# A change to a kernel

A Trainium2 kernel in raw Bass for eight cores. Each change is traced through the code before it is run; then its result is given, and at the end why.

## The inputs

From the reference program:

~~~python
D_MODEL = 2048
BATCH = 8
SEQ = 2048
DEPTH = 4
CHUNK = 64
QBLK = 128
EPS = 1e-6
A_HEADS = 8
A_NOPE = 128
A_ROPE = 64
A_VDIM = 128
A_QLORA = 512
A_KVLORA = 256
ROPE_THETA = 10000.0
B_HEADS = 8
B_HDIM = 128
B_PREV = 8
B_BAND = (B_PREV + 1) * CHUNK
REL_CLIP = 128
SG_WIDTH = D_MODEL
SG_GROUPS = 8
SG_LEN = 128
A_WIDTH = A_HEADS * A_VDIM
B_WIDTH = B_HEADS * B_HDIM
AB_WIDTH = A_WIDTH + B_WIDTH
AB_IN = A_QLORA + A_KVLORA + A_ROPE + 3 * B_WIDTH + AB_WIDTH
N_EVEN = (DEPTH + 1) // 2
N_ODD = DEPTH // 2
kernel_name = "hybrid_mla_bandattn_gmlp_sandwich_adaln"
def setup_inputs(seed: int = 0) -> dict:
    key = jax.random.key(seed)
    ks = jax.random.split(key, 20)
    f32 = jnp.float32
    nrm = lambda k, shp, s: jax.random.normal(k, shp, f32) * s
    return {
        "x": nrm(ks[0], (BATCH, SEQ, D_MODEL), 1.0),
        "c": nrm(ks[1], (BATCH, D_MODEL), 1.0),
        "w_mod": nrm(ks[2], (DEPTH, D_MODEL, 3 * D_MODEL), 0.5 * D_MODEL ** -0.5),
        "b_mod": nrm(ks[3], (DEPTH, 3 * D_MODEL), 0.01),
        "g_pre": 1.0 + nrm(ks[4], (DEPTH, D_MODEL), 0.05),
        "g_post": 1.0 + nrm(ks[5], (DEPTH, D_MODEL), 0.05),
        "ab_w_in": nrm(ks[6], (N_EVEN, D_MODEL, AB_IN), D_MODEL ** -0.5),
        "a_g_q": 1.0 + nrm(ks[7], (N_EVEN, A_QLORA), 0.05),
        "a_w_uq": nrm(ks[8], (N_EVEN, A_QLORA, A_HEADS * (A_NOPE + A_ROPE)), A_QLORA ** -0.5),
        "a_g_kv": 1.0 + nrm(ks[9], (N_EVEN, A_KVLORA), 0.05),
        "a_w_ukv": nrm(ks[10], (N_EVEN, A_KVLORA, A_HEADS * (A_NOPE + A_VDIM)), A_KVLORA ** -0.5),
        "b_rel_bias": nrm(ks[11], (N_EVEN, B_HEADS, 2 * REL_CLIP + 1), 0.5),
        "ab_w_out": nrm(ks[12], (N_EVEN, AB_WIDTH, D_MODEL), AB_WIDTH ** -0.5),
        "sg_w_in": nrm(ks[13], (N_ODD, D_MODEL, 3 * SG_WIDTH), D_MODEL ** -0.5),
        "sg_ln_g": 1.0 + nrm(ks[14], (N_ODD, SG_WIDTH), 0.05),
        "sg_ln_b": nrm(ks[15], (N_ODD, SG_WIDTH), 0.01),
        "sg_w_s": nrm(ks[16], (N_ODD, SG_GROUPS, SG_LEN, SG_LEN), 0.5 * SG_LEN ** -0.5),
        "sg_b_s": 1.0 + nrm(ks[17], (N_ODD, SG_GROUPS, SG_LEN), 0.05),
        "sg_w_out": nrm(ks[18], (N_ODD, SG_WIDTH, D_MODEL), SG_WIDTH ** -0.5),
    }
~~~

## The kernel

This version passes the check below. Parts that the changes do not touch are left out, as marked.

~~~python
import numpy as np
from contextlib import ExitStack
import concourse.bass as bass
import concourse.mybir as mybir
from concourse.bass_utils import run_bass_kernel_spmd
F32 = mybir.dt.float32
BF16 = mybir.dt.bfloat16
AF = mybir.ActivationFunctionType
ALU = mybir.AluOpType
S = 2048
D = 2048
DEPTH = 4
EPS = 1e-6
NEG = -30000.0
T16 = range(16)
NRING = 16
class Marks:
    def __init__(self):
        self.places = {}
        self.counting = True
    def put(self, key, name, value):
        if not self.counting:
            assert self.places[key] == (name, value), key
        else:
            assert key not in self.places, key
            self.places[key] = (name, value)
    def at(self, *key):
        if self.counting:
            return ("pe", 0)
        return self.places[key]
class Blank:
    def matmul(self, *a, **k):
        return self
# ... lines 34 to 37 left out
    def __init__(self, e, name, sems, marks):
        self.e = e
        self.name = name
        self.sems = sems
        self.marks = marks
        self.n = 0
        self.passed = {}
        self.dmas = 0
        self.landed = [0] * NRING
    def wait_ge(self, name, value):
        if value > self.passed.get(name, 0):
            self.passed[name] = value
            self.e.wait_ge(self.sems[name], value)
    def own(self):
        self.wait_ge(self.name, self.n)
    def done(self, ins, *key):
        ins.then_inc(self.sems[self.name], 1)
        self.n += 1
        if key:
            self.marks.put(key, self.name, self.n)
    def dma(self, o, i, *key, transpose=False):
        slot = self.dmas % NRING
        self.dmas += 1
        name = "%s_dma%d" % (self.name, slot)
        self.wait_ge(name, self.landed[slot])
        self.landed[slot] += 16
        if transpose:
            self.e.dma_start_transpose(out=o, in_=i).then_inc(self.sems[name], 16)
        else:
            self.e.dma_start(out=o, in_=i).then_inc(self.sems[name], 16)
        self.marks.put(key, name, self.landed[slot])
class Banks:
    def __init__(self):
        self.emptied = [None] * 8
        self.turn = 0
    def take(self, b, *event):
        before = self.emptied[b]
        self.emptied[b] = event
        return before
    def next(self):
        b = self.turn % 8
        self.turn += 1
        return b
VS = 130
QB, KB, VB, TBB, PTB, STG, TANH = 0, 8, 16, 26, 30, 38, 41
CKV2 = 26
ROPE_C = [3, 5, 7, 9]
LA = 3
# ... lines 86 to 101 left out
def make_jobs():
    jobs = []
    for n in range(16):
        for g in range(4):
            tl = head_tiles(n, g)
            ends = [max(k for k, e in enumerate(tl) if e[1] < 128 * j + 128 and e[2] > 128 * j) for j in range(4)]
            for idx, one in enumerate(tl):
                jobs.append((n, g, idx, [j for j in range(4) if ends[j] == idx], one))
    return jobs
MOD_BEFORE = {(0, 0): (0, 1), (0, 2): (0, 0), (1, 1): (0, 2), (1, 2): (1, 1), (1, 0): (1, 2), (2, 1): (1, 0),
              (2, 0): (2, 1), (2, 2): (2, 0), (3, 1): (2, 2), (3, 2): (3, 1), (3, 0): (3, 2)}
JOBS = make_jobs()
PV_END = len(JOBS) - 1
def in_y(n):
    return n >= 8 and (n - 8) % 4 < 2
class Plan:
    def __init__(self):
        self.steps = []
        self.banks = Banks()
        self.stat = 0
        self.mixy = {}
        self.modend = None
        self.build()
    def add(self, *step):
        self.steps.append(step)
    def st(self):
        self.stat += 1
        return 8 * ((self.stat - 1) % 8)
# ... lines 130 to 175 left out
        def scale(t):
            if t not in scaled:
                scaled.add(t)
                self.add("h0scale", t, self.st())
# ... lines 180 to 191 left out
    def modmm(self, m, buf, grow, b):
        before = self.banks.take(b, "modsum", *m)
        self.add("modmm", *m, buf, grow, b, before)
        if m[2] == 7 and grow == 42:
            self.modend = m
    def modfin(self):
        if self.modend:
            self.add("modfin", *self.modend, 42)
            self.modend = None
    def cq(self, l, t, hr, yr, late):
        b = self.banks.next()
        before = self.banks.take(b, "cq_n", l, t)
        self.add("cq", l, t, hr, yr, b, before, self.st(), late)
    def ckv_pass(self, l, hr, yr, behind):
        self.add("ckvset", l, yr)
        for t in range(16):
            b = self.banks.next()
            before = self.banks.take(b, "ckv_n", l, t)
            self.add("ckv", l, t, hr, yr, b, before, self.st())
            b = self.banks.next()
            before = self.banks.take(b, "qr_m2", l, t)
            self.add("qr", l, t, yr, b, before)
            behind(t)
    def even(self, l, hr, mods):
        yr = 1 - hr
        banks = self.banks
        n_a = len(mods) - 8
        state = {"busy": None, "load": 0, "mm": 0, "cur": -1}
        line = []
        def falloc():
            if not line:
                return banks.next()
            b = next(b for b in line if b != state["busy"])
            line.remove(b)
            line.append(b)
            return b
        def group(kind, n, x, count, cost):
            one = {"kind": kind, "n": n, "x": x, "count": count}
            return [(one, k, cost) for k in range(count)]
        def run(item):
            one, k, _ = item
            if one["kind"] == "load":
                if one["x"] < 4:
                    self.add("woutload", l, one["x"], hr)
                else:
                    self.add("wvload", l + 1, 0, hr)
                return
            if k == 0:
                one["b"] = falloc()
                state["busy"] = one["b"]
                one["before"] = banks.take(one["b"], "evac", l, one["kind"], one["n"], one["x"])
            self.add("fill", l, one, k, hr, yr)
            if k == one["count"] - 1:
                self.add("evac", l, one, yr)
                state["busy"] = None
                if line:
                    line.remove(one["b"])
                    line.append(one["b"])
        def gate(n, tg):
            return group("gate", n, tg, 64, 0.26)
        def qk(n, kind, tg):
            return group(kind, n, tg, 16 if n >= 8 else 4 if kind == "q" else 2, 1.0)
        def va(n, tg):
            return group("va", n, tg, 8, 0.26)
        def vb(p, t2):
            return group("vb", p, t2, 32, 0.51)
        def qkv_a(n):
            return [qk(n, "q", tg) for tg in range(4)] + [qk(n, "k", tg) for tg in range(4)] + [va(n, tg) for tg in range(4)]
        def fills(n):
# ... lines 261 to 284 left out
                    out += f
            if n == 13:
                for tg in range(4):
                    out += gate(14, tg)
                return out + [({"kind": "load", "x": 0}, 0, 0.0)]
            return out + gate(n + 1, 0)
        def mbuf(k):
            return ("W", 0, 8 * (k % 2)) if k < n_a else ("G", yr, 12)
        def m_load():
            k = state["load"]
            state["load"] += 1
            if k < 2:
                after = ("qrT", l, 15)
            elif k < n_a:
                after = ("modmm", *mods[k - 2])
            elif k == n_a:
                after = ("fill", l, "q", 7, 3)
            else:
                after = ("modmm", *mods[k - 1])
            self.add("modload", *mods[k], mbuf(k), after)
        def m_mm():
            k = state["mm"]
            state["mm"] += 1
            assert k >= n_a or state["cur"] < 6
            self.modmm(mods[k], mbuf(k), 30, falloc())
# ... lines 310 to 326 left out
        def behind(t):
            now = []
            if t in (7, 11):
                now = qk(0, "q", t // 4 - 1)
            elif t in (9, 13):
                now = qk(0, "k", t // 4 - 2) + va(0, t // 4 - 2)
            for f in now:
                run(f)
        self.add("ldw", l, 0, yr)
        self.add("ldg", l, 0)
        self.add("ldw", l, 1, yr)
        self.ckv_pass(l, hr, yr, behind)
        for k in range(2):
            m_load()
        self.add("ones", l, 0, yr)
        self.add("ones", l, 1, yr)
        for f in gate(0, 0) + qk(0, "q", 2) + qk(0, "q", 3) + gate(0, 1) + qk(0, "k", 2) + va(0, 2) + gate(0, 2) + qk(0, "k", 3) + va(0, 3) + gate(0, 3):
            run(f)
        line += [0, 1, 2, 6, 7]
        fl = []
        tot = em = 0.0
        hj = 0
        nj = len(JOBS)
        n_head = [40] * 8 + [28] * 8
        pc = {"n": 0, "s": 0}
        ob = {}
        left = {(n, g, j) for n in range(16) for g in range(4) for j in range(4)}
        pvs = []
        for x in range(nj):
            if True:
                n = JOBS[x][0]
                if n != state["cur"]:
                    while fl:
                        run(fl.pop(0))
                    state["cur"] = n
                    hj = 0
# ... lines 363 to 438 left out
        self.banks.turn = 0
    def odd(self, l, hr, mods, final):
        yr = 1 - hr
        banks = self.banks
# ... lines 443 to 445 left out
        def tmp(*event):
            k = tmps["n"] % 3
            tmps["n"] += 1
            before = tmp_free[k]
            tmp_free[k] = event
            return k, before
        def vtile(cg, t):
            b = banks.next()
            before = banks.take(b, "v_stat", l, cg, t)
            k, free = tmp("v_row", l, cg, t)
            self.add("vtile", l, cg, t, hr, b, before, k, free, self.st() if cg == 3 else 0)
        def vload(t):
            self.add("vload", l, t)
        def vnorm(t):
            self.add("vnorm", l, t)
        def mix(t):
            for q in range(4):
                b = banks.next()
                before = banks.take(b, "mix", l, t, q)
                fcs = range(4 * q, 4 * q + 4)
                late = [fc for fc in fcs if (fc, t // 4) in ug]
                k = free = None
                if late:
                    k, free = tmp("mixy", l, t, q)
                    self.mixy[(l, t, q)] = True
                self.add("mix", l, t, q, yr, b, before, late, k, free)
            sv.add(t)
        def unit(fc, tg):
            bg = banks.next()
            bu = banks.next()
            bg_before = banks.take(bg, "silu", l, fc, tg)
            bu_before = banks.take(bu, "unit", l, fc, tg)
            k, free = tmp("unit", l, fc, tg)
            nd = sum(1 for t in range(4 * tg, 4 * tg + 4) if t in sv)
            self.add("unit", l, fc, tg, hr, yr, bg, bg_before, bu, bu_before, k, free, nd)
            ug.add((fc, tg))
        def next_weights(p):
            if p + 1 < 4:
                self.add("wvload", l, p + 1, yr)
            elif p + 1 < 12:
                self.add("pairload", l, p + 1 - 4)
        def m_load(p):
            k = state["load"]
            state["load"] += 1
            a = (16 * ((p + 1) % 2) if p else 0) + 8 * (state["pl"] % 2)
            state["pl"] += 1
            state["buf"].append(a)
            if p == 0:
                after = ("hT", l, 15) if state["pl"] < 3 else ("modmm", *mods[k - 2])
            elif p == 1:
                after = ("modmm", *mods[k - 2])
            elif p < 5:
                after = ("vtile", l, p - 1, 15)
            else:
                after = ("unit_u", l, 2 * (p - 5) + 1, 3)
            self.add("modload", *mods[k], ("W", 0, a), after)
        def m_mm():
            k = state["mm"]
            state["mm"] += 1
            self.modmm(mods[k], ("W", 0, state["buf"].pop(0)), 42, banks.next())
        state = {"load": 0, "mm": 0, "mix": 0, "pl": 0, "buf": []}
        per = [2, 4, 2, 2, 2, 2, 2, 2, 2, 2, 2, 0] if mods else [0] * 12
        def mm_steps(p):
            if p < 2:
                return ((13, 15), (4, 5, 9, 10))[p]
            return (5, 7) if p < 4 else (2, 3)
        def one_mix():
            if state["mix"] < 16:
                t = state["mix"]
                if t + 1 < 16:
                    vnorm(t + 1)
                mix(t)
                if t + 2 < 16:
                    vload(t + 2)
                state["mix"] += 1
# ... lines 521 to 571 left out
def build():
    nc = bass.Bass("TRN2", target_bir_lowering=False)
    def din(name, shape, dt=F32):
        return nc.dram_tensor(name, list(shape), dt, kind="ExternalInput").ap()
    def dscr(name, shape, dt):
        return nc.dram_tensor(name, list(shape), dt).ap()
    x_in = din("x", [S, D])
    ccol = din("ccol", [128, 16])
    w_mod = din("w_mod", [4, D, 6144])
    b_mod = din("b_mod", [4, 6144])
    g_pre = din("g_pre", [4, D])
    g_post = din("g_post", [4, D])
    ab_w_in = din("ab_w_in", [2, D, 5952])
    a_g_q = din("a_g_q", [2, 512])
    a_w_uq = din("a_w_uq", [2, 512, 1536])
    a_g_kv = din("a_g_kv", [2, 256])
    a_w_ukv = din("a_w_ukv", [2, 256, 2048])
    tb43 = din("tb43", [2, 8, 128, 384])
    crep = din("crep", [128, 16])
    ab_w_out = din("ab_w_out", [2, D, D])
    sg_w_in = din("sg_w_in", [2, D, 6144])
    lng_col = din("lng_col", [128, 32])
    lnb_col = din("lnb_col", [128, 32])
    sg_w_s = din("sg_w_s", [2, 8, 128, 128])
    sg_b_s = din("sg_b_s", [2, 1024])
    sg_w_out = din("sg_w_out", [2, D, D])
    ropec = din("ropec", [128, 1024])
    ropes = din("ropes", [128, 1024])
    out = nc.dram_tensor("out", [S, D], F32, kind="ExternalOutput").ap()
    XS = [dscr("XA", [S, D], F32), dscr("XB", [S, D], F32)]
    X_OUT = [XS[1], XS[0], XS[1], out]
    X_IN = [x_in, XS[1], XS[0], XS[1]]
    MODROW = dscr("MODROW", [4, 3, D], F32)
    VR = dscr("VR", [S, D], F32)
    es = ExitStack()
    with es:
        def sb(name, shape, dt):
            return es.enter_context(nc.sbuf_tensor(name, list(shape), dt))
        RG = [sb("RG0", [128, 32768], BF16), sb("RG1", [128, 32768 + 64], BF16)]
        G = [RG[r][:, 0:32768].rearrange("p (k t) -> p k t", t=2048) for r in range(2)]
        W = sb("W", [128, 16384], BF16)
        R = sb("R", [128, 11 * 2048], BF16)
        PS = es.enter_context(nc.psum_tensor("PS", [128, 4096], F32))
        csrep = sb("csrep", [128, 16], BF16)
        acc = sb("acc", [128, 512], F32)
        mrow = sb("mrow", [128, 192], BF16)
        mone = sb("mone", [128, 64], BF16)
        st = sb("st", [128, 64], F32)
        st2 = sb("st2", [128, 32], F32)
        crep_t = sb("crep_t", [128, 16], F32)
        ccol_t = sb("ccol_t", [128, 16], F32)
        sems = {n: es.enter_context(nc.semaphore(n + "_done")) for n in ("pe", "act", "dve", "pool")}
        for n in ("sp", "pool"):
            for k in range(NRING):
                sems["%s_dma%d" % (n, k)] = es.enter_context(nc.semaphore("%s_dma%d" % (n, k)))
        marks = Marks()
        at = marks.at
        plan = Plan()
        steps = plan.steps
        def Rb(a, n):
            return R[:, a * 512:(a + n) * 512]
        def Rf(a, n):
            return Rb(a, n).bitcast(F32)
        def Wb(a, n):
            return W[:, a * 512:(a + n) * 512]
        def Wf(a, n):
            return Wb(a, n).bitcast(F32)
        def bank(b):
            return PS[:, b * 512:(b + 1) * 512]
        def tile(t):
            return slice(t * 128, (t + 1) * 128)
        def tgs(tg):
            return slice(tg * 512, (tg + 1) * 512)
        def strip_rows(v):
            return v.rearrange("(j c) -> j c", c=512).unsqueeze(1).to_broadcast([4, 32, 512])
        def rep_row(v):
            return v.unsqueeze(0).to_broadcast([128, v.shape[0]])
        def kcols(v, c):
            return v.rearrange("p (k c) -> p k c", c=c)
        def krows(src):
            return src.rearrange("(k p) c -> p k c", p=128)
        def mod_view(buf):
            kind, a, k = buf
            return Wb(k, 8) if kind == "W" else RG[a][:, k * 2048:(k + 2) * 2048]
        def x0_view(t):
            k = (6, 7, 0, 1)[t] if t < 4 else 2 + t % 4
            return RG[1][:, k * 4096:(k + 1) * 4096].bitcast(F32)
        def ht0_view(t):
            return (Rb(24, 4), Wb(16, 4), Wb(20, 4))[t % 3]
        def x_view(l, t):
            return (Rf(24, 8), Rf(32, 8), Wf(16 if l % 2 else 0, 8))[(t + 2) % 3]
        def ht_view(l, t):
            return (Rb(40, 4), Wb(24 if l % 2 else 8, 4))[t % 2]
        def cq_stage(t, yr):
            k = t % 6
            return G[yr][:, 1 + k // 3, (k % 3) * 512:(k % 3 + 1) * 512]
        def v_view(n, yr):
            x = n % 2
            if in_y(n):
                c = 14 * 2048 + x * 16 * VS
                return RG[yr][:, c:c + 16 * VS].rearrange("p (t d) -> p t d", d=VS)
            u = (VB + 5 * x) * 512
            return R[:, u:u + 16 * VS].rearrange("p (t d) -> p t d", d=VS)
        def qb(n):
            return Rb(QB + 4 * (n % 2), 4)
        def kb(n):
            return Rb(KB + 4 * (n % 2), 4)
        def ptb(x):
            return Rb(PTB + x % 8, 1)
        def gate_w(n):
            return kcols(Wb(16 + 4 * (n % 2) if n < 15 else 0, 4), 128)
        def qk_w(n, kind):
            if n < 8:
                a = 24 + 2 * (n % 2)
                return kcols(Wb(a, 1), 128) if kind == "q" else kcols(Wb(a + 1, 1), 256)[:, :, 0:128]
            return kcols(Wb(4 * (n % 2) + (0 if kind == "q" else 8), 4), 128)
        def va_w(n):
            return kcols(Wb(25 + 2 * (n % 2), 1), 256)[:, :, 128:256]
        def wv_view(cg, yr):
            return kcols(Wb(16 * (cg % 2), 16), 512) if cg else G[yr][:, :, 0:512]
        def rope_cos(t):
            return Rf(12, 4)[:, t * 64:(t + 1) * 64]
        def rope_sin(t):
            return Rf(21, 4)[:, t * 64:(t + 1) * 64]
        def rope_m1(t, yr):
            return G[yr][:, 6, (t % 2) * 1024:(t % 2 + 1) * 1024].bitcast(F32)
        def rope_m2(t):
            return Rf(4 + 2 * (t % 2), 2)
        def pair_views(pr):
            a = 16 * (pr % 2)
            return kcols(Wb(a, 8), 256), kcols(Wb(a + 8, 8), 256)
        BST = Rf(6, 2)
        E = Rf(32, 8).rearrange("p (c i) -> p c i", i=128)
# ... lines 705 to 708 left out
        def pe_program(q):
            e = q.e
            for step in steps:
                kind = step[0]
                if kind == "modmm":
                    l, k, s, buf, _, b, before = step[1:]
                    q.wait_ge(*at("csrep"))
                    q.wait_ge(*at("modload", l, k, s))
                    if before:
                        q.wait_ge(*at(*before))
# ... lines 719 to 725 left out
                elif kind == "cq":
# ... lines 727 to 731 left out
                    for kc in range(16):
                        wv = Rb(28 + kc, 1) if l == 0 else G[yr][:, kc, 1536:2048]
                        ins = e.matmul(bank(b), G[hr][:, kc, tile(t)], wv, start=kc == 0, stop=kc == 15)
                    q.done(ins, "cq", l, t)
                elif kind == "ckv":
                    l, t, hr, yr, b, before, _ = step[1:]
                    q.wait_ge(*at("wckv", l))
                    q.wait_ge(*at(*before))
                    for kc in range(16):
                        ins = e.matmul(bank(b)[:, 0:320], G[hr][:, kc, tile(t)], Wb(0, 10)[:, kc * 320:(kc + 1) * 320], start=kc == 0, stop=kc == 15)
                    q.done(ins, "ckv", l, t)
                elif kind == "qr":
                    l, t, yr, b, before = step[1:]
                    q.wait_ge(*at("cqT", l, t))
                    q.wait_ge(*at(*before))
                    for kc in range(4):
                        q.wait_ge(*at("wuqr", l, kc))
                        ins = e.matmul(bank(b), G[yr][:, 12 + kc, tile(t)], Wb(12 + kc, 1), start=kc == 0, stop=kc == 3)
                    q.done(ins, "qr", l, t)
                elif kind == "fill":
                    l, one, k, hr, yr = step[1:]
                    what, n, x, b = one["kind"], one["n"], one["x"], one["b"]
                    H, Y = G[hr], G[yr]
                    if k == 0:
                        q.wait_ge(*at(*one["before"]))
                    if what == "gate":
                        if k == 0:
                            q.wait_ge(*at("ldg", l, n))
                        j, kc = k // 16, k % 16
                        ins = e.matmul(bank(b)[:, j * 128:(j + 1) * 128], H[:, kc, tile(4 * x + j)], gate_w(n)[:, kc, :], start=kc == 0, stop=kc == 15)
                    elif what in ("q", "k"):
                        if k == 0:
# ... lines 764 to 771 left out
                        else:
                            if k == 0:
                                for t in range(4 * x, 4 * x + 4):
                                    q.wait_ge(*at("ckvT", l, t, 0))
                                    q.wait_ge(*at("ckvT", l, t, 1))
                            rhs = Y[:, 8, tgs(x)] if k == 0 else Rb(CKV2, 4)[:, tgs(x)]
                        ins = e.matmul(bank(b), qk_w(n, what)[:, k, :], rhs, start=k == 0, stop=k == one["count"] - 1)
                    elif what == "va":
                        if k == 0:
                            q.wait_ge(*at("ldw", l, n, "k"))
                            for t in range(4 * x, 4 * x + 4):
                                q.wait_ge(*at("ckvT", l, t, 0))
                                q.wait_ge(*at("ckvT", l, t, 1))
                        j, kc = k // 2, k % 2
                        t = 4 * x + j
# ... lines 787 to 795 left out
                elif kind == "score":
                    l, x, b, before, yr = step[1:]
                    n, g, idx, ends, (kt, c0, c1, how) = JOBS[x]
                    Y = G[yr]
                    q.wait_ge(*at("consts"))
                    q.wait_ge(*at(*before))
                    q.wait_ge(*at("evac", l, "q", n, g))
# ... lines 803 to 805 left out
                    if n < 8:
                        rc, kc = ROPE_C[n // 2], 10 + n % 2
                        q.wait_ge(*at("krT", l, kt))
                        for t in range(4 * g, 4 * g + 4):
                            q.wait_ge(*at("qrT", l, t))
                        e.matmul(ps, kb(n)[:, tile(kt)], qb(n)[:, qs], start=True, stop=False)
                        if how == "d":
# ... lines 813 to 820 left out
                elif kind == "pv":
# ... lines 822 to 828 left out
                    if n < 8:
                        q.wait_ge(*at("evac", l, "va", n, kt // 4))
                    else:
                        q.wait_ge(*at("evac", l, "vb", (n - 8) // 2, kt // 2))
# ... lines 833 to 894 left out
        def act_program(q):
            e = q.e
            def root(c, n, *key):
                q.own()
                q.done(e.activation(out=st[:, c + 1:c + 2], in_=st[:, c:c + 1], func=AF.Sqrt, bias=EPS, scale=1.0 / n), *key)
            for step in steps:
# ... lines 901 to 911 left out
                elif kind == "cq":
# ... lines 913 to 916 left out
                    elif l == 0:
                        q.wait_ge(*at("h0", 2 + t // 3))
                    q.done(e.activation(out=cq_stage(t, yr), in_=bank(b), func=AF.Square, accum_out=st[:, c:c + 1]))
                    root(c, 512, "cq_root", l, t)
                elif kind == "ckv":
                    l, t, hr, yr, b, _, c = step[1:]
                    tmp = G[yr][:, 4, (t % 4) * 512:(t % 4 + 1) * 512].bitcast(F32)
                    q.wait_ge(*at("ckv", l, t))
                    if t >= 4:
                        q.wait_ge(*at("ckv_n", l, t - 4))
                    q.done(e.activation(out=tmp[:, 0:256], in_=bank(b)[:, 0:256], func=AF.Square, accum_out=st[:, c:c + 1]))
                    root(c, 256, "ckv_root", l, t)
                elif kind == "evac":
                    l, one, yr = step[1:]
                    what, n, x, b = one["kind"], one["n"], one["x"], one["b"]
                    if what == "q":
                        continue
                    q.wait_ge(*at("fill", l, what, n, x))
                    if n == 1 and what in ("k", "va"):
                        q.wait_ge(*at("qr_m2", l, 15))
                    if what == "gate":
                        if n or x:
                            q.wait_ge(*at("evac", l, "gate", n - (x == 0), (x - 1) % 4))
                        q.done(e.activation(out=Rf(TANH, 2), in_=bank(b), func=AF.Tanh, scale=0.5), "tanh", l, n, x)
                    elif what == "k":
                        q.done(e.activation(out=kb(n)[:, tgs(x)], in_=bank(b), func=AF.Copy), "evac", l, what, n, x)
                    elif what == "va":
                        q.done(e.activation(out=v_view(n, yr)[:, 4 * x:4 * x + 4, 0:128], in_=bank(b).rearrange("p (j d) -> p j d", d=128), func=AF.Copy),
                               "evac", l, what, n, x)
                    else:
# ... lines 947 to 1003 left out
        def dve_program(q):
            e = q.e
            def recip(c, n=1):
                q.done(e.reciprocal(st[:, c + 2:c + 3], st[:, c + 1:c + 2]))
                q.own()
            for step in steps:
# ... lines 1010 to 1082 left out
                elif kind == "ckv":
# ... lines 1084 to 1092 left out
                    if t >= 4:
                        q.wait_ge(*at("ckvT", l, t - 4, 0))
                        q.wait_ge(*at("ckvT", l, t - 4, 1))
                        q.wait_ge(*at("krT", l, t - 4))
                    q.done(e.tensor_tensor(tmp[:, 0:64], kr, rope_cos(t), ALU.mult))
                    q.done(e.tensor_tensor(tmp[:, 64:128].rearrange("p (a c) -> p a c", c=32), kr.rearrange("p (a c) -> p a c", c=32)[:, ::-1, :],
# ... lines 1099 to 1101 left out
                    q.done(e.tensor_tensor(sg[:, 448:512], tmp[:, 0:64], tmp[:, 64:128], ALU.add), "kr_rot", l, t)
                    q.wait_ge(*at("gkv", l))
                    q.done(e.scalar_tensor_tensor(sg[:, 0:256], bank(b)[:, 0:256], st[:, c + 2:c + 3], Wf(30, 1), ALU.mult, ALU.mult), "ckv_n", l, t)
                elif kind == "qr":
                    l, t, yr, b, _ = step[1:]
                    m1, m2 = rope_m1(t, yr), rope_m2(t)
                    q.wait_ge(*at("qr", l, t))
                    if t >= 2:
                        q.wait_ge(*at("qr_rot", l, t - 2))
                    q.done(e.tensor_tensor(m1.rearrange("p (h c) -> p h c", c=64), bank(b).rearrange("p (h c) -> p h c", c=64),
                                           rope_cos(t).unsqueeze(1).to_broadcast([128, 8, 64]), ALU.mult))
# ... lines 1113 to 1129 left out
                elif kind == "evac":
# ... lines 1131 to 1135 left out
                    elif what == "q":
                        q.wait_ge(*at("fill", l, what, n, x))
                        if n == 1:
                            q.wait_ge(*at("qr_rot", l, 15))
                        q.done(e.tensor_copy(qb(n)[:, tgs(x)], bank(b)), "evac", l, what, n, x)
                    elif what == "vb":
# ... lines 1142 to 1246 left out
                            q.done(ins)
                elif kind == "unit":
                    l, fc, tg, hr, yr, bg, _, bu, _, k, free, nd = step[1:]
                    q.wait_ge(*at("silu", l, fc, tg))
                    q.wait_ge(*at("unit_u", l, fc, tg))
                    if nd:
                        q.wait_ge(*at("unit_sv", l, fc, tg))
                    q.done(e.tensor_tensor(G[yr][:, fc, tgs(tg)], bank(bu), Rf(2 * k, 2), ALU.mult), "unit", l, fc, tg)
        def pool_program(q):
            e = q.e
            for step in steps:
                kind = step[0]
                if kind == "modload":
                    l, k, s, buf, after = step[1:]
                    if after:
                        q.wait_ge(*at(*after))
                        if after[0] == "qrT":
                            q.wait_ge(*at("krT", after[1], 15))
                            q.wait_ge(*at("ckvT", after[1], 15, 0))
                            q.wait_ge(*at("ckvT", after[1], 15, 1))
                        if after[0] == "hT":
                            q.wait_ge(*at("xstore", l - 2, 15))
                    q.dma(kcols(mod_view(buf), 2048), krows(w_mod[l, s * 256:(s + 1) * 256, k * 2048:(k + 1) * 2048]), "modload", l, k, s)
                elif kind == "wcq":
                    l, hr = step[1:]
                    if l == 0:
                        q.dma(kcols(Rb(28, 16), 512), krows(ab_w_in[0, :, 0:512]), "wcq", 0)
                    else:
                        q.wait_ge(*at("unit_u", l - 1, 15, 3))
                        q.dma(G[hr][:, :, 1536:2048], krows(ab_w_in[l // 2, :, 0:512]), "wcq", l)
                elif kind == "rest":
                    l = step[1]
# ... lines 1279 to 1281 left out
                    for kc in range(4):
                        q.dma(kcols(Wb(12 + kc, 1), 64), a_w_uq[l // 2, kc * 128:(kc + 1) * 128, :].rearrange("p (h c) -> p h c", c=192)[:, :, 128:192], "wuqr", l, kc)
                elif kind == "qr":
                    l, t, yr, b, _ = step[1:]
                    k = t % 4
                    m1, m2 = rope_m1(t, yr), rope_m2(t)
                    q.wait_ge(*at("qr_m2", l, t))
                    if t >= 4:
                        q.wait_ge(*at("qrT", l, t - 4))
                    else:
                        for u in (9, 10, 11, 15):
                            q.wait_ge(*at("cqT", l, u))
                    q.done(e.tensor_tensor(G[yr][:, 2, k * 512:(k + 1) * 512], m1, m2, ALU.add), "qr_rot", l, t)
                elif kind == "ldw":
                    l, n, yr = step[1:]
                    i = l // 2
                    if n < 8:
                        a = 24 + 2 * (n % 2)
                        if n >= 2:
                            q.wait_ge(*at("fill", l, "va", n - 2, 3))
                        elif l == 0:
                            q.wait_ge(*at("modrow", 0, 1))
# ... lines 1304 to 1317 left out
                elif kind == "ldg":
# ... lines 1319 to 1321 left out
                    elif n >= 2:
                        q.wait_ge(*at("fill", l, "gate", n - 2, 3))
                    elif l == 0:
                        for t in (13, 14, 15):
# ... lines 1326 to 1330 left out
                elif kind == "ldv":
# ... lines 1332 to 1334 left out
                    else:
                        q.wait_ge(*at("fill", l, "va", 7, 3))
                        q.wait_ge(*at("modrow", l + 1, 2))
                    q.dma(kcols(Wb(24, 8), 256), krows(ab_w_in[l // 2, :, 2880 + p * 256:2880 + (p + 1) * 256]), "ldv", l, p)
                elif kind == "woutload":
                    l, cg, hr = step[1:]
                    if cg == 0:
                        q.wait_ge(*at("fill", l, "gate", 14, 3))
                        q.wait_ge(*at("fill", l, "vb", 3, 7))
                        q.dma(kcols(Wb(16, 16), 512), krows(ab_w_out[l // 2, :, 0:512]), "wout", l, 0)
                    else:
                        q.wait_ge(*at("fill", l, "gate", 15, 3))
                        q.dma(G[hr][:, :, tgs(cg)], krows(ab_w_out[l // 2, :, tgs(cg)]), "wout", l, cg)
                elif kind == "wvload":
                    l, cg, yr = step[1:]
                    if cg == 0:
                        q.wait_ge(*at("fill", l - 1, "gate", 15, 3))
                    elif cg == 1:
                        q.wait_ge(*at("out", l - 1, 15, 3))
# ... lines 1354 to 1401 left out
        def sp_program(q):
            for step in steps:
# ... lines 1404 to 1418 left out
                elif kind == "modmm":
                    l, k, s, buf, ga, b, _ = step[1:]
                    if s == 0:
# ... lines 1422 to 1424 left out
                        if (l, k) in ((0, 2), (3, 1)):
                            q.wait_ge(*at("ckv_n", max(0, l - 1), 15))
                        late = ga == 30 and k != 0
                        if ga == 42:
# ... lines 1429 to 1472 left out
                elif kind == "loadx":
# ... lines 1474 to 1478 left out
                    elif l % 2 == 0:
                        if t == 0:
                            q.wait_ge(*at("fill", l, "gate", 15, 3))
                            q.wait_ge(*at("wout", l, 2))
                        else:
# ... lines 1484 to 1506 left out
                elif kind == "cqput":
                    l, t, yr = step[1:]
                    q.wait_ge(*at("cq_n", l, 15))
                    q.dma(G[yr][:, 12:16, tile(t)], cq_stage(t, yr), "cqT", l, t, transpose=True)
                elif kind == "rope":
                    l = step[1]
                    if l:
                        q.wait_ge(*at("h", l - 1, 15))
                    else:
                        q.wait_ge(*at("h0", 15))
                    q.dma(Rf(12, 4), ropec[:, :], "ropec", l)
                    if not l:
                        q.wait_ge(*at("hT", 0, 15))
                    q.dma(Rf(21, 4), ropes[:, :], "ropes", l)
                elif kind == "ckv":
                    l, t, hr, yr, b, _, c = step[1:]
                    sg = G[yr][:, 1, (t % 4) * 512:(t % 4 + 1) * 512]
                    q.wait_ge(*at("ckv_n", l, t))
                    q.dma(G[yr][:, 8, tile(t)].unsqueeze(1), sg[:, 0:128], "ckvT", l, t, 0, transpose=True)
                    q.dma(Rb(CKV2, 4)[:, tile(t)].unsqueeze(1), sg[:, 128:256], "ckvT", l, t, 1, transpose=True)
                    q.dma(G[yr][:, 10:12, tile(t)], sg[:, 256:512], "krT", l, t, transpose=True)
                elif kind == "qr":
                    l, t, yr = step[1:4]
                    q.wait_ge(*at("qr_rot", l, t))
                    q.dma(G[yr][:, 3:10:2, tile(t)], G[yr][:, 2, (t % 4) * 512:(t % 4 + 1) * 512], "qrT", l, t, transpose=True)
                elif kind == "ldtb":
                    l, m = step[1:]
                    if m >= 2:
                        q.wait_ge(*at("bias", l, max(x for x, job in enumerate(JOBS) if job[0] == m + 6 and job[4][3] >= 3)))
                    else:
                        q.wait_ge(*at("fill", l, "va", 7, 3))
                    q.dma(Rf(TBB + 2 * (m % 2), 2)[:, 0:384], tb43[l // 2, m], "tb_raw", l, m)
                elif kind == "fin":
                    l, x, h, b, s, c, yr = step[1:]
                    if h == 1:
                        n, g = JOBS[x][:2]
                        q.wait_ge(*at("fin", l, n, g, 0))
                        q.wait_ge(*at("fin", l, n, g, 1))
                        q.dma(G[yr][:, n, tgs(g)].rearrange("p (j t) -> p j t", t=128), Rb(STG + s % 3, 1), "yT", l, n, g, transpose=True)
                elif kind == "out":
                    l, t = step[1:3]
# ... lines 1548 to 1592 left out
            def _(e):
                pe_program(Queue(e, "pe", sems, marks))
            @block.scalar
            def _(e):
                act_program(Queue(e, "act", sems, marks))
            @block.vector
            def _(e):
                dve_program(Queue(e, "dve", sems, marks))
            @block.gpsimd
            def _(e):
                pool_program(Queue(e, "pool", sems, marks))
            @block.sync
            def _(e):
                sp_program(Queue(e, "sp", sems, marks))
    return nc
def _host_inputs(inputs, b):
# ... lines 1609 to 1611 left out
    def col(v):
        return np.ascontiguousarray(np.asarray(v, dtype=f).reshape(-1, 128).T)
    def cols(m):
        return np.ascontiguousarray(np.concatenate([col(m[l]) for l in range(m.shape[0])], axis=1))
# ... lines 1616 to 1619 left out
    TB = tab[:, :, idx]
# ... lines 1621 to 1624 left out
    tb43[:, :, 64:128, 256:384] = TB[:, :, :, 64:192]
    crep = np.ascontiguousarray(np.broadcast_to(tab[:, :, 256].reshape(1, 16), (128, 16)), dtype=f)
    half = 32
    freqs = (10000.0 ** (-np.arange(half, dtype=f) / f(half))).astype(f)
    ang = (np.arange(S, dtype=f)[:, None] * freqs[None, :]).astype(f)
    co, si = np.cos(ang).astype(f), np.sin(ang).astype(f)
    def tiles(m):
        return np.ascontiguousarray(m.reshape(16, 128, 64).transpose(1, 0, 2).reshape(128, 1024), dtype=f)
    d = {
        "x": x, "ccol": col(c),
        "w_mod": inputs["w_mod"], "b_mod": inputs["b_mod"],
        "g_pre": inputs["g_pre"], "g_post": inputs["g_post"],
        "ab_w_in": inputs["ab_w_in"], "a_g_q": inputs["a_g_q"], "a_w_uq": inputs["a_w_uq"],
        "a_g_kv": inputs["a_g_kv"], "a_w_ukv": inputs["a_w_ukv"],
        "tb43": tb43, "crep": crep, "ab_w_out": inputs["ab_w_out"],
        "sg_w_in": inputs["sg_w_in"], "lng_col": cols(np.asarray(inputs["sg_ln_g"])), "lnb_col": cols(np.asarray(inputs["sg_ln_b"])),
        "sg_w_s": inputs["sg_w_s"], "sg_b_s": np.asarray(inputs["sg_b_s"], dtype=f).reshape(2, 1024), "sg_w_out": inputs["sg_w_out"],
        "ropec": tiles(np.concatenate([co, co], 1)), "ropes": tiles(np.concatenate([-si, si], 1)),
    }
    return {k: np.ascontiguousarray(np.asarray(v, dtype=f)) for k, v in d.items()}
_NC = {}
def kernel(**inputs):
    inputs = {k: np.asarray(v) for k, v in inputs.items()}
    if DEPTH not in _NC:
        _NC[DEPTH] = build()
    nc = _NC[DEPTH]
    shared = None
    in_maps = []
    for b in range(8):
        m = _host_inputs(inputs, b) if shared is None else dict(shared)
        if shared is None:
            shared = m
        else:
            m["x"] = np.ascontiguousarray(inputs["x"][b], dtype=np.float32)
            m["ccol"] = np.ascontiguousarray(np.asarray(inputs["c"][b], dtype=np.float32).reshape(-1, 128).T)
        in_maps.append(m)
    res = run_bass_kernel_spmd(nc, in_maps, core_ids=list(range(8)))
    return np.stack([np.asarray(r["out"]) for r in res.results], axis=0).astype(np.float32)
~~~

## The check

Each version is built for the chip and then run in the instruction-level simulator with its race detector on. The run must end, and the outputs must be finite and agree with the reference within bounds. A version can fail by a data race, a semaphore race, a deadlock, NaN or inf, wrong values, a read of memory that it has not written, or a refusal by the build. The simulator fills memory that was never written with NaN and refuses most reads of bytes that still belong to an earlier tile.

## Change 1, to the kernel above

~~~diff
--- before.py
+++ after.py
@@ -208,10 +208,13 @@
             b = self.banks.next()
             before = self.banks.take(b, "ckv_n", l, t)
             self.add("ckv", l, t, hr, yr, b, before, self.st())
+            if t:
+                self.add("turn", l, t - 1, yr)
             b = self.banks.next()
             before = self.banks.take(b, "qr_m2", l, t)
             self.add("qr", l, t, yr, b, before)
             behind(t)
+        self.add("turn", l, 15, yr)
     def even(self, l, hr, mods):
         yr = 1 - hr
         banks = self.banks
@@ -621,7 +624,7 @@
         crep_t = sb("crep_t", [128, 16], F32)
         ccol_t = sb("ccol_t", [128, 16], F32)
         sems = {n: es.enter_context(nc.semaphore(n + "_done")) for n in ("pe", "act", "dve", "pool")}
-        for n in ("sp", "pool"):
+        for n in ("sp", "pool", "act"):
             for k in range(NRING):
                 sems["%s_dma%d" % (n, k)] = es.enter_context(nc.semaphore("%s_dma%d" % (n, k)))
         marks = Marks()
@@ -926,6 +929,13 @@
                         q.wait_ge(*at("ckv_n", l, t - 4))
                     q.done(e.activation(out=tmp[:, 0:256], in_=bank(b)[:, 0:256], func=AF.Square, accum_out=st[:, c:c + 1]))
                     root(c, 256, "ckv_root", l, t)
+                elif kind == "turn":
+                    l, t, yr = step[1:]
+                    if t % 2 == 0:
+                        q.wait_ge(*at("kr_rot", l, t))
+                        q.dma(G[yr][:, 10:12, tile(t)], G[yr][:, 1, (t % 4) * 512 + 256:(t % 4 + 1) * 512], "krT", l, t, transpose=True)
+                    q.wait_ge(*at("qr_rot", l, t))
+                    q.dma(G[yr][:, 3:10:2, tile(t)], G[yr][:, 2, (t % 4) * 512:(t % 4 + 1) * 512], "qrT", l, t, transpose=True)
                 elif kind == "evac":
                     l, one, yr = step[1:]
                     what, n, x, b = one["kind"], one["n"], one["x"], one["b"]
@@ -1524,11 +1534,8 @@
                     q.wait_ge(*at("ckv_n", l, t))
                     q.dma(G[yr][:, 8, tile(t)].unsqueeze(1), sg[:, 0:128], "ckvT", l, t, 0, transpose=True)
                     q.dma(Rb(CKV2, 4)[:, tile(t)].unsqueeze(1), sg[:, 128:256], "ckvT", l, t, 1, transpose=True)
-                    q.dma(G[yr][:, 10:12, tile(t)], sg[:, 256:512], "krT", l, t, transpose=True)
-                elif kind == "qr":
-                    l, t, yr = step[1:4]
-                    q.wait_ge(*at("qr_rot", l, t))
-                    q.dma(G[yr][:, 3:10:2, tile(t)], G[yr][:, 2, (t % 4) * 512:(t % 4 + 1) * 512], "qrT", l, t, transpose=True)
+                    if t % 2:
+                        q.dma(G[yr][:, 10:12, tile(t)], sg[:, 256:512], "krT", l, t, transpose=True)
                 elif kind == "ldtb":
                     l, m = step[1:]
                     if m >= 2:
~~~

### Trace

1. The diff in order.
   - `ckv_pass`: a step `("turn", l, t - 1, yr)` goes between the `ckv` and `qr` steps of trips 1 to 15, and `turn 15` after the loop. It takes no bank and no `st` column.
   - `sems`: 16 names, `act_dma0` to `act_dma15`, are added.
   - `act_program`: a `turn` branch issues `krT` for even t and `qrT` for every t.
   - `sp_program`: `krT` stays for odd t only, and the `qr` branch goes, with its wait on `qr_rot`.

2. Semaphores. The names were 4 engine counters plus 32 ring entries, and become 52 of 256. Each even layer adds 8 + 16 = 24 ACT DMAs. `dma` takes `slot = self.dmas % NRING`, waits for `landed[slot]`, then adds 16. In the first layer, DMAs 0 to 15 use slots 0 to 15 at target 16. DMA 16 uses slot 0, waits for 16, and targets 32. The second layer starts at count 24, slot 8, which stands at 16, and waits for that. One DMA per semaphore is in flight, so no other increment can satisfy a wait. The Trainium skill asks for one semaphore per in-flight slot, and the ring provides it.

3. Marks. Could a key be put twice or not at all? `krT` for t = 0, 2, ..., 14 comes from ACT and for 1, 3, ..., 15 from SP, 16 keys in total. `qrT` 0 to 15 comes from ACT only. Consumers use `at(...)`, which returns the new semaphore name, so score, modload, DVE and Pool waits follow the move. The helper lines of `Blank` are left out.

4. Operands. The ACT source for `krT` is `G[yr][:, 1, (t % 4) * 512 + 256:(t % 4 + 1) * 512]`. At t = 2 that is columns 1280 to 1536, identical to `sg[:, 256:512]`. The destination is rows 10 and 11, as before. The `qrT` line is copied unchanged: 512 columns into rows 3, 5, 7, 9. Both are bf16 in SBUF, and the Trainium skill allows a plain DMA transpose from SP or ACT.

5. Is the `krT` source complete at `kr_rot` rather than at `ckv_n`? The last printed write before `ckv_n` is to `sg[:, 448:512]`, and it carries `"kr_rot"`. The `ckv_n` instruction writes only `sg[:, 0:256]`, which the even `krT` does not read. The other write of the rotated key and the `ckvset` clearing are in left-out lines. What is visible between `kr_rot` and `ckv_n` on DVE is only the `gkv` wait, so the earlier wait loses just that wait and the write to columns 0 to 255. DVE counts in FIFO order, so earlier DVE writes are covered.

6. Reuse of the staging. At t = 4, DVE waits for `ckvT` 0 halves 0 and 1 and `krT` 0 before the visible writes of slot 0. `krT` 0 now resolves to ACT's semaphore. At t = 15 it waits for `krT` 11, an SP key. Pool waits for `qrT` t - 4 before rewriting the same quarter of row 2: trip 4 for `qrT` 0, trip 15 for `qrT` 11. Both read sides close.

7. Destinations under earlier users. Row 3, 5, 7, 9 writes follow `qr_rot`, for which Pool in trips 0 to 3 waits for `cqT` 9, 10, 11, 15, after `cq_n` 15. For `l = 2`, columns 1536 to 2047 hold weights read by `cq`. `krT` 12 follows `kr_rot` 12, derived from `ckv` 12, and PE issues every `cq` before it. MATMULs finish in program order by the Trainium skill. That overwrite is ordered.

8. Can ACT blocking in `turn` make a cycle? Trip 0: ACT does `ckv` 0. Trip 1: ACT does `ckv` 1, then `turn` 0, which waits for `kr_rot` 0 and `qr_rot` 0. These need PE and DVE `ckv` 0 and `qr` 0, and the Pool addition, all earlier steps. Trip 7: `turn` 6 waits for `qr_rot` 6; Pool `qr` 6 needs `qrT` 2, issued in trip 3. DVE `ckv` 7 needs `krT` 3 from SP. At the end, `turn` 15 precedes the first `modload` that waits for `qrT` 15. The `behind` evacuations on ACT come after `turn` t - 1 and before `turn` t, and `turn` t needs only `qr` t, which precedes them. Every new edge points to an earlier step, so no cycle appears.

9. What went with SP's removed wait? SP used to pass `qr_rot` 15 before later transfers. Its `ckv` branch still waits for `ckv_n` t. Pool `modload` waits for `qrT` 15, which implies PE `qr` 15, before overwriting W. A later `yT` write into rows 1 or 2 follows `fin`. PE scores of head 0 wait for `krT` and for all four `qrT` of a group, so by group 3 every staging read has finished before head 1 reaches row 1. Some SP `modmm` lines are left out; the printed one names its own `ckv_n` wait.

10. Two transposing streams. SP still issues `ckvT` and odd `krT`, while ACT issues `qrT` and even `krT`. Does anything hold them apart? SP `ckv` t waits only for `ckv_n` t; ACT `turn` t - 1 only for `qr_rot` t - 1 and possibly `kr_rot`. SP's two `ckvT` of tile t can be in flight with ACT's `qrT` t - 1. The Trainium skill says two such streams can silently corrupt both outputs, and that the later must wait for the earlier's full count. No printed line provides that, so on silicon this is a real hazard. Their SBUF bytes, however, are disjoint: rows 1, 8 and `CKV2` against rows 2, 3, 5, 7, 9. It is therefore neither a byte race nor an unordered semaphore. It is a crossbar effect, and the check runs an instruction-level simulator; whether that models the crossbar is not shown.

11. Weighing. Dependencies, staging reuse, rings and step order all close. The riskiest new byte access is the even `krT` read of staging row 1, closed by DVE's wait on `krT` t - 4 and by `kr_rot`. The remaining fault is the concurrency of step 10, unsafe on the chip but not an overlap of bytes. A check that enforced it would most likely report a race. The forecast is a pass in the simulator, with that reservation.

Verdict before the run: it passes the check (chance of passing: 60 in 100).

### Result

The version failed with a data race.

~~~text
RaceCondition: Serialization hazard (transpose DMA then transpose DMA): the earlier instruction completes at semaphore $116 >= 64 and engine Activation has only waited for $116 >= 48 when the current instruction issues; two descriptor streams (different issuing engines or SWDGE queues) may have crossbar transposes in flight at the same time. On trn2 both complete with status ok while whole source rows can land in the wrong columns of both destinations. Make that engine wait for the value the earlier instruction completes at, its full completion count: a smaller count, or waiting only until the earlier instruction has issued, is not enough.
Earlier instruction:
I-47590 :  SP DmaTransposeAnt out=[dt.bfloat16@RG1_set+26496:[[32832, 128], [2048, 4], [1, 128]]] in=[dt.bfloat16@RG1_set+4096:[[32832, 128], [1, 512]]] tile_src_rows=16 tile_src_cols=128  update:S[sp_dma12]+=16
Current instruction:
I-34705 : ACT DmaTransposeAnt out=[dt.bfloat16@RG1_set+20480:[[32832, 128], [2048, 2], [1, 128]]] in=[dt.bfloat16@RG1_set+2304:[[32832, 128], [1, 256]]] tile_src_rows=16 tile_src_cols=128  update:S[act_dma0]+=16
~~~

## Trying a fix

Step 10 found the fault. The message's pair is SP's `cqT` 15 (row 12, `sp_dma12`, complete at 64; Activation waited for 48) and ACT's `krT` 0 (row 10, `act_dma0`). Full-count handoffs are needed both ways, `cqT` included; SP must also wait after `turn` 15, before `yT`.

~~~diff
--- before.py
+++ after.py
@@ -932,4 +932,12 @@
                 elif kind == "turn":
                     l, t, yr = step[1:]
+                    if t == 0:
+                        for u in T16:
+                            q.wait_ge(*at("cqT", l, u))
+                    for u in (t, min(t + 1, 15)):
+                        q.wait_ge(*at("ckvT", l, u, 0))
+                        q.wait_ge(*at("ckvT", l, u, 1))
+                        if u % 2:
+                            q.wait_ge(*at("krT", l, u))
                     if t % 2 == 0:
                         q.wait_ge(*at("kr_rot", l, t))
@@ -1537,4 +1545,9 @@
                     if t % 2:
                         q.dma(G[yr][:, 10:12, tile(t)], sg[:, 256:512], "krT", l, t, transpose=True)
+                elif kind == "turn":
+                    l, t, yr = step[1:]
+                    if t % 2 == 0:
+                        q.wait_ge(*at("krT", l, t))
+                    q.wait_ge(*at("qrT", l, t))
                 elif kind == "ldtb":
                     l, m = step[1:]
~~~

ACT's `turn` t follows all SP transposes through `ckv` t + 1, and SP issues none until that turn has landed, so the streams alternate. ACT waits on SP's earlier `ckv` step and SP on ACT's same turn, which adds no cycle. Earlier `hT` transposes are ordered only through PE's `cq`; a detector that ignores such chains, or a left-out transpose on another queue, is the remaining risk. Chance of passing: 85 in 100.

The patched version passed the check.

The run confirms that full-count waits in both directions satisfy the detector; the patched version was not run on a chip. They cure the fault. ACT's and SP's transposes no longer overlap, and SP also stops in `turn`; the moved transposes stay on ACT. No hunk was tested alone. That `hT` transposes run on SP is a guess at left-out lines. "Only through PE's `cq`" is too narrow: `self.wait_ge(name, self.landed[slot])` also orders transfers sharing a slot.

## Why change 1 failed

The deciding rule, in the message and in the Trainium skill, is that the later stream's first transpose must wait for the earlier stream's full completion count; disjoint bytes do not matter. Before the change, the printed transposes all came from SP, one stream. The skill measures silent corruption on trn2 for two streams in flight, so the results on a chip could be wrong too (not run).

The trace in hindsight. Step 10 found the fault and then dropped it: "It is therefore neither a byte race nor an unordered semaphore." It cited the skill's rule that the later stream must wait for the full count, saw no such wait, and still set the fault aside as "a crossbar effect" that the check might not model. Step 11 then called it "unsafe on the chip" and forecast a pass. The rule it had cited should have carried the verdict.

Step 10 also listed only `ckvT` and odd `krT` as SP's transposes and left out `cqT`, which `cqput` issues with `transpose=True`. The Pool waits of step 7 for `cqT` 9, 10, 11 and 15 stand before `qr_rot`, while `turn` 0 issues `krT` 0 after `kr_rot` 0 alone, so they come too late for it. Step 4 called the operands legal for ACT, which is true of one transpose alone and says nothing about a second stream.

Step 9 asked what went with SP's removed wait, but looked at bytes alone. SP's later `yT` transposes needed a wait for ACT's last `qrT` as well, which the patched version supplies in SP's `turn` branch.

To carry over. When a change moves some DMA transposes to another issuing engine, check at every handoff, in both directions, that the next transpose waits for the full count of every transpose still in flight from the other engine, earlier phases such as `cqT` and later ones such as `yT` included; disjoint buffers do not excuse it.
